# mLSTM phase: full-width tensor-engine operands for the 32-row decode chunk, and start-up loads of the first weights and inputs in halves

A Trainium2 kernel in Tile, reviewed for correctness before it was run.

## The reference

~~~python
import math
import jax, jax.numpy as jnp
from jax import lax
import numpy as np
D_MODEL = 1024
BATCH = 1
SEQ = 1024
DEPTH = 2
DEC_BATCH = 1
DEC_SEQ = 32
PAST_LEN = 256
CHUNK = 64
N_A_LAYERS = DEPTH // 2
N_B_LAYERS = DEPTH - N_A_LAYERS
M_HEADS = 8
M_DV = D_MODEL // M_HEADS
M_DK = M_DV // 2
A_SPLITS = (M_HEADS * M_DK, 2 * M_HEADS * M_DK, 2 * M_HEADS * M_DK + M_HEADS * M_DV,
            2 * M_HEADS * M_DK + 2 * M_HEADS * M_DV, 2 * M_HEADS * M_DK + 2 * M_HEADS * M_DV + M_HEADS)
A_PROJ = 2 * M_HEADS * M_DK + 2 * M_HEADS * M_DV + 2 * M_HEADS
WINDOW = 128
WIN_CHUNKS = WINDOW // CHUNK
N_Q_HEADS = 16
N_KV_HEADS = 2
HEAD_DIM = 64
GROUP = N_Q_HEADS // N_KV_HEADS
D_ATT = N_Q_HEADS * HEAD_DIM
D_FF = ((8 * D_MODEL // 3 + 255) // 256) * 256
DEEPNORM_ALPHA = (2 * DEPTH) ** 0.25
DEEPNORM_BETA = (8 * DEPTH) ** -0.25
LN_EPS = 1e-5
HEAD_NORM_EPS = 1e-6
kernel_name = "yoco_mlstm_swa_sink_alibi_deepnorm_step"
F32 = jnp.float32
def layer_norm(x, g, b):
    xf = x.astype(F32)
    mu = jnp.mean(xf, -1, keepdims=True)
    var = jnp.mean(jnp.square(xf - mu), -1, keepdims=True)
    return ((xf - mu) * lax.rsqrt(var + LN_EPS) * g.astype(F32) + b.astype(F32)).astype(x.dtype)
def swiglu(x, w_gu, w_down):
    g, u = jnp.split(x @ w_gu, 2, axis=-1)
    return (jax.nn.silu(g) * u) @ w_down
def mlstm_chunk(q, k, v, ig, lf, C0, n0, m0):
    L = q.shape[2]
    b = jnp.cumsum(lf, axis=-1)
    causal = jnp.tril(jnp.ones((L, L), bool))
    log_d = jnp.where(causal, b[..., :, None] - b[..., None, :] + ig[..., None, :], -jnp.inf)
    inter = b + m0[..., None]
    m = jnp.maximum(inter, jnp.max(log_d, -1))
    d = jnp.exp(log_d - m[..., None])
    w_inter = jnp.exp(inter - m)
    qk = jnp.einsum('bhtd,bhsd->bhts', q, k) * d
    num = w_inter[..., None] * jnp.einsum('bhtd,bhde->bhte', q, C0) + jnp.einsum('bhts,bhse->bhte', qk, v)
    den = w_inter * jnp.einsum('bhtd,bhd->bht', q, n0) + jnp.sum(qk, -1)
    h = num / jnp.maximum(jnp.abs(den), jnp.exp(-m))[..., None]
    m_new = m[..., -1]
    w_end = jnp.exp(b[..., -1:] - b + ig - m_new[..., None])
    decay = jnp.exp(inter[..., -1] - m_new)
    C_new = decay[..., None, None] * C0 + jnp.einsum('bhs,bhsd,bhse->bhde', w_end, k, v)
    n_new = decay[..., None] * n0 + jnp.einsum('bhs,bhsd->bhd', w_end, k)
    return h, C_new, n_new, m_new
def mlstm_mixer(x, w_in, b_gate, g_norm, w_out, C0, n0, m0):
    B, T, _ = x.shape
    H = M_HEADS
    q, k, v, o, ig, fg = jnp.split(x @ w_in, A_SPLITS, axis=-1)
    heads = lambda a, dd: a.reshape(B, T, H, dd).transpose(0, 2, 1, 3).astype(F32)
    q = heads(q, M_DK)
    k = heads(k, M_DK) * (M_DK ** -0.5)
    v = heads(v, M_DV)
    gates = jnp.concatenate([ig, fg], -1).astype(F32) + b_gate.astype(F32)
    ig = gates[..., :H].transpose(0, 2, 1)
    lf = jax.nn.log_sigmoid(gates[..., H:]).transpose(0, 2, 1)
    L = min(CHUNK, T)
    nc = T // L
    def to_chunks(a):
        return jnp.moveaxis(a.reshape(a.shape[:2] + (nc, L) + a.shape[3:]), 2, 0)
    def step(carry, xs):
        C, n, m = carry
        h, C, n, m = mlstm_chunk(*xs, C, n, m)
        return (C, n, m), h
    (C, n, m), h = lax.scan(step, (C0.astype(F32), n0.astype(F32), m0.astype(F32)),
                            (to_chunks(q), to_chunks(k), to_chunks(v), to_chunks(ig), to_chunks(lf)))
    h = jnp.moveaxis(h, 0, 2).reshape(B, H, T, M_DV).transpose(0, 2, 1, 3)
    h = h * lax.rsqrt(jnp.mean(h * h, -1, keepdims=True) + HEAD_NORM_EPS)
    h = h.reshape(B, T, H * M_DV) * g_norm.astype(F32) * jax.nn.sigmoid(o.astype(F32))
    return h.astype(x.dtype) @ w_out, C, n, m
def alibi_slopes():
    return jnp.exp2(-8.0 * jnp.arange(1, N_Q_HEADS + 1, dtype=F32) / N_Q_HEADS)
def sink_attention(q, k, v, sinks, bias):
    s = jnp.einsum('bcqhgd,bckhd->bchgqk', q, k).astype(F32) * (HEAD_DIM ** -0.5) + bias
    sk = sinks.astype(F32).reshape(N_KV_HEADS, GROUP)[:, :, None, None]
    mx = jnp.maximum(jnp.max(s, -1, keepdims=True), sk)
    p = jnp.exp(s - mx)
    p = p / (jnp.sum(p, -1, keepdims=True) + jnp.exp(sk - mx))
    return jnp.einsum('bchgqk,bckhd->bcqhgd', p.astype(v.dtype), v)
def swa_prompt(x, k, v, w_q, sinks, w_out, slopes):
    B, T, _ = x.shape
    nc = T // CHUNK
    wk = WINDOW + CHUNK
    q = (x @ w_q).reshape(B, nc, CHUNK, N_KV_HEADS, GROUP, HEAD_DIM)
    pad = ((0, 0), (WINDOW, 0), (0, 0), (0, 0))
    kc = jnp.pad(k, pad).reshape(B, nc + WIN_CHUNKS, CHUNK, N_KV_HEADS, HEAD_DIM)
    vc = jnp.pad(v, pad).reshape(B, nc + WIN_CHUNKS, CHUNK, N_KV_HEADS, HEAD_DIM)
    kw = jnp.concatenate([kc[:, j:j + nc] for j in range(WIN_CHUNKS + 1)], axis=2)
    vw = jnp.concatenate([vc[:, j:j + nc] for j in range(WIN_CHUNKS + 1)], axis=2)
    dist = jnp.arange(CHUNK)[:, None] - jnp.arange(wk)[None, :] + WINDOW
    alibi = -slopes.reshape(N_KV_HEADS, GROUP, 1, 1) * jnp.abs(dist).astype(F32)
    key_pos = jnp.arange(nc)[:, None] * CHUNK - WINDOW + jnp.arange(wk)[None, :]
    bias = jnp.where((key_pos >= 0)[:, None, None, None, :], alibi[None], -jnp.inf)[None]
    o = sink_attention(q, kw, vw, sinks, bias)
    return o.reshape(B, T, D_ATT) @ w_out
def swa_sample(x, k_cache, v_cache, k, v, w_q, sinks, w_out, slopes):
    B, T, _ = x.shape
    W = k_cache.shape[1]
    q = (x @ w_q).reshape(B, 1, T, N_KV_HEADS, GROUP, HEAD_DIM)
    kw = jnp.concatenate([k_cache.astype(k.dtype), k], axis=1)[:, None]
    vw = jnp.concatenate([v_cache.astype(v.dtype), v], axis=1)[:, None]
    dist = jnp.arange(T)[:, None] - jnp.arange(W + T)[None, :] + W
    bias = (-slopes.reshape(N_KV_HEADS, GROUP, 1, 1) * jnp.abs(dist).astype(F32))[None, None]
    o = sink_attention(q, kw, vw, sinks, bias)
    return o.reshape(B, T, D_ATT) @ w_out
def trunk(x, C0s, n0s, m0s, k_cache, v_cache, w_in_a, b_gate_a, g_norm_a, w_out_a, w_kv,
          w_q_b, sinks_b, w_out_b, w_gu, w_down, ln_g, ln_b):
    slopes = alibi_slopes()
    Cs, ns, ms = [], [], []
    k_sh = v_sh = None
    for layer in range(DEPTH):
        if layer < N_A_LAYERS:
            mix, C, n, m = mlstm_mixer(x, w_in_a[layer], b_gate_a[layer], g_norm_a[layer], w_out_a[layer],
                                       C0s[layer], n0s[layer], m0s[layer])
            Cs.append(C)
            ns.append(n)
            ms.append(m)
        else:
            if layer == N_A_LAYERS:
                B, T, _ = x.shape
                kv = (x @ w_kv).reshape(B, T, 2, N_KV_HEADS, HEAD_DIM)
                k_sh, v_sh = kv[:, :, 0], kv[:, :, 1]
            j = layer - N_A_LAYERS
            if k_cache is None:
                mix = swa_prompt(x, k_sh, v_sh, w_q_b[j], sinks_b[j], w_out_b[j], slopes)
            else:
                mix = swa_sample(x, k_cache, v_cache, k_sh, v_sh, w_q_b[j], sinks_b[j], w_out_b[j], slopes)
        x = layer_norm(DEEPNORM_ALPHA * x + mix, ln_g[layer, 0], ln_b[layer, 0])
        x = layer_norm(DEEPNORM_ALPHA * x + swiglu(x, w_gu[layer], w_down[layer]), ln_g[layer, 1], ln_b[layer, 1])
    return x, jnp.stack(Cs), jnp.stack(ns), jnp.stack(ms), k_sh, v_sh
def setup_inputs(seed: int = 0) -> dict:
    key = jax.random.key(seed)
    ks = jax.random.split(key, 24)
    nrm = lambda k, shape, scale: jax.random.normal(k, shape, F32) * scale
    win_rows = min(WINDOW, PAST_LEN)
    b_i = nrm(ks[9], (N_A_LAYERS, M_HEADS), 0.1)
    b_f = jnp.linspace(3.0, 6.0, M_HEADS, dtype=F32)[None, :] + nrm(ks[10], (N_A_LAYERS, M_HEADS), 0.1)
    return {
        "x_prompt": nrm(ks[0], (BATCH, SEQ, D_MODEL), 1.0),
        "x_sample": nrm(ks[1], (DEC_BATCH, DEC_SEQ, D_MODEL), 1.0),
        "state_C": nrm(ks[2], (N_A_LAYERS, DEC_BATCH, M_HEADS, M_DK, M_DV), 0.1),
        "state_n": nrm(ks[3], (N_A_LAYERS, DEC_BATCH, M_HEADS, M_DK), 0.3),
        "state_m": nrm(ks[4], (N_A_LAYERS, DEC_BATCH, M_HEADS), 1.0),
        "cache_k": nrm(ks[5], (DEC_BATCH, win_rows, N_KV_HEADS, HEAD_DIM), 1.0),
        "cache_v": nrm(ks[6], (DEC_BATCH, win_rows, N_KV_HEADS, HEAD_DIM), 1.0),
        "w_in_a": nrm(ks[7], (N_A_LAYERS, D_MODEL, A_PROJ), D_MODEL ** -0.5),
        "b_gate_a": jnp.concatenate([b_i, b_f], axis=-1),
        "g_norm_a": 1.0 + nrm(ks[11], (N_A_LAYERS, M_HEADS * M_DV), 0.02),
        "w_out_a": nrm(ks[12], (N_A_LAYERS, M_HEADS * M_DV, D_MODEL), DEEPNORM_BETA * (M_HEADS * M_DV) ** -0.5),
        "w_kv": nrm(ks[13], (D_MODEL, 2 * N_KV_HEADS * HEAD_DIM), D_MODEL ** -0.5),
        "w_q_b": nrm(ks[14], (N_B_LAYERS, D_MODEL, D_ATT), D_MODEL ** -0.5),
        "sinks_b": nrm(ks[15], (N_B_LAYERS, N_Q_HEADS), 0.5),
        "w_out_b": nrm(ks[16], (N_B_LAYERS, D_ATT, D_MODEL), DEEPNORM_BETA * D_ATT ** -0.5),
        "w_gu": nrm(ks[17], (DEPTH, D_MODEL, 2 * D_FF), D_MODEL ** -0.5),
        "w_down": nrm(ks[18], (DEPTH, D_FF, D_MODEL), DEEPNORM_BETA * D_FF ** -0.5),
        "ln_g": 1.0 + nrm(ks[19], (DEPTH, 2, D_MODEL), 0.02),
        "ln_b": nrm(ks[20], (DEPTH, 2, D_MODEL), 0.02),
    }
def reference(x_prompt, x_sample, state_C, state_n, state_m, cache_k, cache_v, w_in_a, b_gate_a, g_norm_a,
              w_out_a, w_kv, w_q_b, sinks_b, w_out_b, w_gu, w_down, ln_g, ln_b):
    B = x_prompt.shape[0]
    C0 = jnp.zeros((N_A_LAYERS, B, M_HEADS, M_DK, M_DV), F32)
    n0 = jnp.zeros((N_A_LAYERS, B, M_HEADS, M_DK), F32)
    m0 = jnp.zeros((N_A_LAYERS, B, M_HEADS), F32)
    y_prompt, p_C, p_n, p_m, p_k, p_v = trunk(x_prompt, C0, n0, m0, None, None, w_in_a, b_gate_a, g_norm_a,
                                              w_out_a, w_kv, w_q_b, sinks_b, w_out_b, w_gu, w_down, ln_g, ln_b)
    y_sample, s_C, s_n, s_m, s_k, s_v = trunk(x_sample, state_C, state_n, state_m, cache_k, cache_v, w_in_a,
                                              b_gate_a, g_norm_a, w_out_a, w_kv, w_q_b, sinks_b, w_out_b,
                                              w_gu, w_down, ln_g, ln_b)
    rows = min(WINDOW, x_prompt.shape[1])
    return (y_prompt, y_sample, p_C, p_n, p_m, p_k[:, -rows:], p_v[:, -rows:], s_C, s_n, s_m, s_k, s_v)
_drawn_inputs = setup_inputs
def setup_inputs(seed=0):
    import zlib
    import numpy as np
    out = dict(_drawn_inputs(seed))
    spreads = {}
    factors = {'g_norm_a': 69.336, 'sinks_b': 8.0, 'cache_k': 2.677}
    for name, (base, spread) in spreads.items():
        noise = np.random.default_rng([zlib.crc32(name.encode()), seed]).standard_normal(out[name].shape)
        drawn = base * np.exp(spread * noise) if base else spread * noise
        out[name] = __import__('jax').numpy.asarray(drawn.astype(out[name].dtype))
    for name, factor in factors.items():
        out[name] = (out[name] * factor).astype(out[name].dtype)
    return out
~~~

## The kernel before

This version passed the check below.

Parts that the change does not touch are left out, as marked.

~~~python
from contextlib import ExitStack
import numpy as np
import concourse.bass as bass
import concourse.tile as tile
from concourse import mybir
from concourse._compat import with_exitstack
F32 = mybir.dt.float32
F32R = mybir.dt.float32r
AF = mybir.ActivationFunctionType
ALU = mybir.AluOpType
PSUM = bass.MemoryType.PSUM
DRAM = bass.MemoryType.DRAM
P = 128
D = 1024
KT = D // P
SEQ = 1024
DEC = 32
T = SEQ + DEC
DEPTH = 2
HEADS = 8
PAIRS = HEADS // 2
DK = 64
DV = 128
QH = 16
HD = 64
D_FF = 2816
FT = D_FF // P
BLOCKS = ((0, 1), (2, 3), (4, 5), (6, 7), (8, 9, 10))
FIRST, TAIL = 2, 4
VISITS = [(0, i) for i in range(FIRST)] + [(1, i) for i in reversed(range(FIRST))]
ALPHA = float((2 * DEPTH) ** 0.25)
LN_EPS = 1e-5
HEAD_NORM_EPS = 1e-6
NEG = -1e30
NG = 2 * HEADS
WD = D + 4 * NG
RAW = 3
SLOTS = 5
GAP_M = (0.6, 1.666, 1.519, 1.5)
GAP_A = 0.46
FEED_W = 1.7
FEED = 2.0
LN_PACE = (
# ... lines 44 to 46 left out
LN_LAG = {(2, 0): 7.0}
RUSH = (3.2, 0.8, 0.6, 2.8, 0.8, 1.0, 0.6)
GRP = ((0, 384), (384, 384), (768, 288))
N4 = T // 4
HALF = T // 2
CH = [(c, c * P, P if c < 8 else DEC, c // 3, (c % 3) * P) for c in range(9)]
# ... lines 53 to 76 left out
def pipeline(seq, stages, order=None):
# ... lines 78 to 81 left out
    while n[-1] < total:
        moved = False
        for i in order or range(len(stages)):
            work, _, lag, pause = stages[i]
            if not can(i) or (i + 1 < len(stages) and n[i] - n[i + 1] > stages[i + 1][2]):
                continue
            if i and n[i - 1] - n[i] <= lag and n[i - 1] < total:
                continue
            item = seq[n[i]]
            work(*item)
# ... lines 92 to 97 left out
class Weights:
    FACTORS = ("a1", "a2", "b2", "s2", "s1", "s3", "s4")
    def __init__(self, nc, pool, units, pairs, on_vector):
        self.nc, self.pool, self.units, self.on_vector = nc, pool, units, on_vector
        self.nload = self.njob = 0
        self.raw, self.parts, self.home, self.live = {}, {}, {}, set()
        self.jobs, self.last = [], {}
        self.wait, self.ahead, self.pause = 0.0, False, FEED_W
        u = 0
        while u < len(units):
            if u in pairs:
                self.jobs += [(u, f) for f in self.FACTORS]
                self.last[u] = self.last[u + 1] = len(self.jobs) - 1
                u += 2
            else:
                self.jobs += [(u, 0), (u, 1)]
                self.last[u] = len(self.jobs) - 1
                u += 1
    def load_to(self, i):
        while self.nload <= i and self.nload < len(self.units):
            u = self.nload
            ap = self.units[u]
            w = ap.shape[-1]
            r = self.pool.tile([P, WD], F32, name=f"wr{u}", tag="wr", bufs=RAW)
            self.nc.sync.dma_start(r[:, :w], ap)
            self.raw[u] = r
            self.nload += 1
    def _source(self, u, f):
        n = self.units[u].shape[-1] // 2
        if f in (0, 1):
            return self.raw[u][:, f * n : (f + 1) * n]
        sub, add = self.nc.vector.tensor_sub, self.nc.vector.tensor_add
        a, b = self.raw[u], self.raw[u + 1]
        a1, a2, b1, b2 = a[:, :n], a[:, n : 2 * n], b[:, :n], b[:, n : 2 * n]
        if f == "b2":
            sub(a1, a1, b1)
        elif f == "s2":
            add(b1, b1, b2)
            sub(b2, b2, a1)
        elif f == "s1":
            sub(a2, a2, b2)
        return {"a1": a1, "a2": a2, "b2": b2, "s1": b1, "s2": b2, "s3": a1, "s4": a2}[f]
    def _next(self):
        if self.njob == len(self.jobs):
            return False
        key = self.jobs[self.njob]
        u, f = key
        if key not in self.home and len(self.live) == SLOTS:
            return False
        if key in self.home and any(self.home.get(k) is self.home[key] for k in self.parts):
            return False
        self.load_to(u if f in (0, 1) else u + 1)
        r = self._source(u, f)
        w = r.shape[-1]
        if key in self.home:
            hi, lo = self.home[key]
        else:
            self.live.add(key)
            hi = self.pool.tile([P, WD // 2], F32R, name=f"wh{u}_{f}", tag="wh", bufs=SLOTS)[:, :w]
            lo = self.pool.tile([P, WD // 2], F32R, name=f"wl{u}_{f}", tag="wl", bufs=SLOTS)[:, :w]
        self.nc.scalar.copy(hi, r)
        eng = self.nc.vector if key in self.on_vector else self.nc.gpsimd
        eng.tensor_sub(lo, r, hi.bitcast(F32))
        self.parts[key] = (hi, lo)
        self.njob += 1
        if f in (1, "s4"):
            del self.raw[u]
            if f == "s4":
                del self.raw[u + 1]
                u += 1
            self.load_to(u + RAW)
        return True
    def split_to(self, i):
# ... lines 171 to 178 left out
    def done(self, u, f=None):
        for k in (0, 1) if f is None else (f,):
            self.parts.pop((u, k))
            self.live.discard((u, k))
# ... lines 183 to 189 left out
def kernel_body(ctx: ExitStack, tc: tile.TileContext, A, O):
# ... lines 191 to 193 left out
    ENG = {"p": nc.gpsimd, "v": nc.vector}
    uid = [0]
    def pool(name, space=None, side=None):
        kw = {}
        if space is not None:
            kw["space"] = space
        if side is not None:
            kw["side"] = side
        return tc.tile_pool(name=name, bufs=1, reuse_waits="tile", **kw)
    def new(p, tag, shape, dt=F32, bufs=1):
        uid[0] += 1
        return p.tile(list(shape), dt, name=f"{tag}_{uid[0]}", tag=tag, bufs=bufs)
    base = ctx.enter_context(pool("base"))
    psd = ctx.enter_context(pool("psd", PSUM))
    dram = ctx.enter_context(tc.tile_pool(name="scr", bufs=1, space=DRAM))
    units, on_vector, pairs = [], set(), set()
    def add(name, idx):
        units.append(A[name][idx] if idx is not None else A[name])
        return len(units) - 1
    def add_pair(name, idx):
# ... lines 214 to 217 left out
    U_Q, U_K, U_V = [], [], []
    for j in range(PAIRS):
        U_Q.append(add("wqk", 2 * j))
        U_K.append(add("wqk", 2 * j + 1))
        v = ("wv", 2 * j - 2) if j else ("wvg", 0)
        U_V.append((add(*v), add(v[0], v[1] + 1)))
    U_O = [add("wo", m) for m in range(8)]
    U_OUT_A = [[add("wout_a", m) for m in range(8)]] * 2
    U_UP, U_DN = [], []
    def add_ffn(layer):
# ... lines 228 to 232 left out
            up[i] = add_pair("gu", 2 * (layer * FT + i))
        for b in range(TAIL):
            dn.append([add_pair("dn", 4 * (layer * TAIL + b) + 2 * j) for j in range(2)])
        dn.append([add("dnt", KT * layer + m) for m in range(KT)])
        on_vector.update((u, 1) for u in dn[TAIL])
        on_vector.update((u, f) for i in range(FIRST) for c in range(2) for u in up[i, c] for f in range(2))
        U_UP.append(up)
        U_DN.append(dn)
    add_ffn(0)
    U_KV, U_QB = [], []
    for _ in range(2):
        U_KV.append([add("wkv", u) for u in range(2)])
        U_QB.append([add("wqb", u) for u in range(4)])
    U_QB[1] += [add("wqb", u) for u in range(4, 8)]
    U_QB[0] += U_QB[1][4:]
    U_OUT_B = [[add("wout_b", u) for u in range(8)] for _ in range(2)]
    add_ffn(1)
    on_vector.update((u, f) for u in U_OUT_A[0] + U_OUT_B[0] + U_OUT_B[1] for f in range(2))
    on_vector.update((u, f) for u in U_Q[:1] for f in range(2))
    W = Weights(nc, base, units, pairs, on_vector)
    wv.feed = W.feed
    ident = base.tile([P, P], F32, name="ident")
    onesm = base.tile([P, P], F32, name="onesm")
    lng = base.tile([P, 4, KT], F32, name="lng")
    lnb = base.tile([P, 4, KT], F32, name="lnb")
    nsink = base.tile([P, QH], F32, name="nsink")
    eps_ln = base.tile([P, 1], F32, name="eps_ln")
    eps_hn = base.tile([P, 1], F32, name="eps_hn")
    nc.gpsimd.memset(onesm[:], 1.0 / D)
    nc.gpsimd.memset(eps_ln[:], LN_EPS)
    nc.gpsimd.memset(eps_hn[:], HEAD_NORM_EPS)
    ACT = base.tile([P, KT, T], F32, name="act")
    SX = base.tile([P, 2, KT, T], F32R, name="sx")
    def views(t):
        return [[t[:, k, t0 : t0 + n] for t0, n in GRP] for k in range(KT)]
    act, sxh, sxl = views(ACT), views(SX[:, 0]), views(SX[:, 1])
    act_g = [ACT[:, :, t0 : t0 + n] for t0, n in GRP]
    scr = dram.tile([P, KT, T], F32, name="scrx")
    OPS = ("x11", "x21", "t2", "t4", "t1", "t3", "x22")
    hs = {o: dram.tile([P, FT // 2, 2, 2, N4], F32, name=f"hs_{o}") for o in (*OPS, "x12")}
# ... lines 273 to 277 left out
    def gemm(out, lhs, rhs, start=True, stop=True, again=False):
# ... lines 279 to 282 left out
        for k, ((ah, al), (bh, bl)) in enumerate(zip(lhs, rhs)):
            nc.tensor.matmul(out, ah, bh, start=start and k == 0, stop=False, **kw)
            nc.tensor.matmul(out, ah, bl, start=False, stop=False, **kw)
            nc.tensor.matmul(out, al, bh, start=False, stop=stop and k == last, **kw)
            wv.tick(us)
    def psbank():
        return new(psx[1][0], "d", [P, 512], F32, bufs=psx[1][1])
    def psdense(g):
        return psbank()[:, : GRP[g][1]]
    def tiles_of(half):
        hi, lo = half
# ... lines 294 to 303 left out
    def split_act(k, g):
        nc.scalar.copy(sxh[k][g][:], act[k][g][:])
        nc.vector.tensor_sub(sxl[k][g][:], act[k][g][:], sxh[k][g][:].bitcast(F32))
    def group(g):
        return slice(g * N4, (g + 1) * N4)
    QUARTERS = [(group(g), (g % 2, slice(0, N4))) for g in range(4)]
    squared = set()
    def ln_task(z_, lps, grp, li, last, final):
        cols, (c, zs) = grp
        w = cols.stop - cols.start
        rush = final and grp is QUARTERS[2]
        y = RUSH if rush else LN_PACE[li & 1][last]
        acc = z_[:, 0:2, c, zs]
# ... lines 317 to 324 left out
        pm = new(lps, "ln", [P, 512], bufs=3 if li & 1 else 2)[:, :w]
        nc.tensor.matmul(pm, onesm[:], acc[:, 0, :], start=True, stop=True)
        yield y[1]
        for s in range(n + 2):
# ... lines 329 to 332 left out
            if s >= 3:
                (nc.gpsimd if rush or li & 1 and not (last or s & 1) else nc.vector).tensor_add(acc, acc, sq[s - 2])
            yield y[2]
        if not rush:
# ... lines 337 to 339 left out
        for i in range(1 + rush):
            nc.tensor.matmul(pv, onesm[:], acc[:, i, :], start=(i == 0), stop=(i == rush))
        squared.add((li, cols.start // N4))
        yield y[4]
# ... lines 344 to 351 left out
        for s in range(n + 3):
            if s < n:
                eng = nc.gpsimd if rush and s & 1 else nc.vector
                eng.tensor_mul(z2(s), z2(s), rs.unsqueeze(1).broadcast_to([P, 2, w]))
            kk = s - 1
            if 0 <= kk < n:
                for k in (2 * kk, 2 * kk + 1):
                    z, gk, bk = ACT[:, k, cols], lng[:, li, k : k + 1], lnb[:, li, k : k + 1]
                    if rush and k & 1:
                        nc.gpsimd.tensor_scalar(z, z, gk, bk, op0=ALU.mult, op1=ALU.add)
                    elif li & 1 and last and k & 1:
                        nc.vector.tensor_scalar(z, z, gk, bk, op0=ALU.mult, op1=ALU.add)
# ... lines 364 to 374 left out
            if kk >= 0 and not final:
                eng = nc.gpsimd if kk & li & 1 else nc.vector
                eng.tensor_sub(s2(1, kk), z2(kk), s2(0, kk).bitcast(F32))
            yield y[6]
    class LastNorm:
        def __init__(self, z_, lps, grp, li):
            self.cols, (c, zs) = grp
            self.li, self.w = li, self.cols.stop - self.cols.start
            self.buf = lambda i, n=1: z_[:, i : i + n, c, zs] if n > 1 else z_[:, i, c, zs]
            self.bank = lambda: new(lps, "ln", [P, 512], bufs=3)[:, : self.w]
            self.i = -1
            self.centred = False
# ... lines 387 to 389 left out
        def centre(self, k, n=1):
            c = self.pc.unsqueeze(1).broadcast_to([P, n, self.w]) if n > 1 else self.pc
            z = self.z(k, n)
            nc.vector.scalar_tensor_tensor(z, c, float(KT // 2), z, op0=ALU.mult, op1=ALU.subtract)
        def product(self, i, ps):
            if i == 3:
                wv.drain(self.task, lambda: self.centred)
            if i == KT - 1:
                wv.drain(self.task)
# ... lines 399 to 406 left out
        def run(self):
            acc, sq = self.buf(0, 2), [self.buf(2 + 2 * i, 2) for i in range(3)]
            yield 1.2
            self.pc = self.bank()
            nc.tensor.matmul(self.pc, onesm[:], self.buf(10), start=True, stop=True)
            yield 0.6
            self.centre(3)
# ... lines 414 to 423 left out
            nc.scalar.activation(sq[1], self.z(2, 2), AF.Square)
            nc.gpsimd.tensor_add(acc, self.z(0, 2), self.z(2, 2))
            yield 1.0
            nc.vector.tensor_add(sq[0], sq[0], sq[1])
# ... lines 428 to 439 left out
        def end(self, ps):
# ... lines 441 to 443 left out
            last = KT - 1
            nc.tensor.matmul(pm, onesm[:], acc, start=True, stop=False)
            nc.tensor.matmul(pv, onesm[:], q, start=True, stop=False)
            nc.tensor.matmul(pm, onesm[:], self.z(last - 1), start=False, stop=False)
            nc.tensor.matmul(pv, onesm[:], q6, start=False, stop=False)
            nc.vector.tensor_sub(self.z(last), self.z(last), ps)
            nc.tensor.matmul(pm, onesm[:], self.z(last), start=False, stop=True)
            nc.scalar.activation(q7, self.z(last), AF.Square)
            nc.tensor.matmul(pv, onesm[:], q7, start=False, stop=True)
            nc.scalar.activation(d2, pm, AF.Square)
            def shift(p):
# ... lines 455 to 491 left out
            run(g, cols, after)
            if g == 0 and li & 1:
                nc.scalar.preload_act_table_set("natural_log_exp_and_others")
            last = g >= 3
            tasks.append(wv.launch(ln_task(box[0].z, box[0].lnps, QUARTERS[g], li, last, final)))
            box[0].norms = tasks
        return tasks
    ea = ExitStack()
    pa = ea.enter_context(pool("pa"))
    psa = ea.enter_context(pool("psa", PSUM))
    nc.scalar.preload_act_table_set("natural_log_exp_and_others")
    eg = ExitStack()
    gp = eg.enter_context(pool("gates", side="right"))
    warm = new(psa, "T", [P, 512], bufs=2)
    for _ in range(12):
        nc.tensor.matmul(warm[:, :P], onesm[:], onesm[:], start=True, stop=True)
    for g, (t0, n) in enumerate(GRP):
        if g == 0:
            W.load_to(0)
            for k in range(KT):
                nc.sync.dma_start(act[k][g][:], A["x"][:, k, t0 : t0 + n])
            W.load_to(1)
        else:
            for k in range(0, KT, 2):
                nc.sync.dma_start(act_g[g][:, k : k + 2], A["x"][:, k : k + 2, t0 : t0 + n])
        if g == 2:
            W.load_to(2)
        if g == 0:
            gbias = pa.tile([40, 1], F32, name="gbias")
            sm0 = pa.tile([HEADS, 1], F32, name="sm0")
            nc.sync.dma_start(gbias[0:8], A["b_gate"][0:8])
            nc.sync.dma_start(gbias[32:40], A["b_gate"][8:16])
            nc.sync.dma_start(sm0[:], A["state_m"])
            gt = gp.tile([P, 9, NG], F32, name="gt")
            smask = gp.tile([HEADS, 384], F32, name="smask")
            sel = gp.tile([HEADS, PAIRS, P], F32, name="sel")
            cmask = pa.tile([P, P], F32, name="cmask")
            nc.sync.dma_start(smask[:], A["smask"])
            nc.sync.dma_start(ident[:], A["ident"])
    W.split_to(0)
    for g in range(3):
# ... lines 533 to 535 left out
            W.split_to(1)
    nc.sync.dma_start(sel[:], A["sel"])
    nc.sync.dma_start(cmask[:], A["cmask"])
    nc.sync.dma_start(nsink[:], A["sinks"].partition_broadcast(P))
    nc.vector.tensor_scalar_mul(nsink[:], nsink[:], -1.0)
    nc.sync.dma_start(lng[:], A["lng"])
    nc.sync.dma_start(lnb[:], A["lnb"])
    gnorm = pa.tile([P, KT], F32, name="gnorm")
    nc.sync.dma_start(gnorm[:], A["gnorm"])
    nc.vector.tensor_scalar_mul(gnorm[:], gnorm[:], -1.0)
    cols = [pa.tile([P, 3, 96], F32, name=f"cols{g}") for g in range(3)]
    dcol = pa.tile([P, PAIRS, 9], F32, name="dcol")
    dec = pa.tile([HEADS, 9], F32, name="dec")
    scr_m = [dram.tile([HEADS, n], F32, name=f"scrm{g}") for g, (_, n) in enumerate(GRP)]
    scr_w = [dram.tile([HEADS, n], F32, name=f"scrw{g}") for g, (_, n) in enumerate(GRP)]
    qT, kT, vt = {}, {}, {}
    def alloc_pair(j):
        qT[j] = new(pa, "qT", [P, T], bufs=2)
        kT[j] = new(pa, "kT", [P, T], bufs=2)
        vt[j] = new(pa, "vt", [P, 9, 2, DV + 1], bufs=2)
        nc.gpsimd.memset(vt[j][:, :, 0, DV : DV + 1], 1.0)
        nc.gpsimd.memset(vt[j][:, :, 1, DV : DV + 1], 1.0)
    def proj_q(j, g):
        t0, n = GRP[g]
        ps = project(U_Q[j], g)
        nc.scalar.copy(qT[j][:, t0 : t0 + n], ps)
    def proj_k(j, g):
        t0, n = GRP[g]
        ps = project(U_K[j], g)
        nc.vector.tensor_scalar_mul(kT[j][:, t0 : t0 + n], ps, DK ** -0.5)
    def proj_v(j):
        ua, ub = U_V[j]
        parts = [W.get(ua), W.get(ub)]
        m = 256 if j else 256 + NG
        rhs = []
        for k in range(KT):
            hi, lo = parts[k // 4][k % 4 // 2]
            s = slice((k % 2) * m, (k % 2) * m + m)
            rhs.append((hi[:, s], lo[:, s]))
        for c, c0, L, g, off in CH:
            v = vt[j][:L, c, :, 0:DV]
            if L < P:
                ps = psbank()[: 2 * L, :m]
                for k, (wh, wl) in enumerate(rhs):
                    both = xs[:, k]
                    nc.tensor.matmul(ps, both, wh, start=k == 0, stop=False)
                    nc.tensor.matmul(ps, both, wl, start=False, stop=k == KT - 1)
                    wv.tick(2 * (m / 2400.0 + 0.003))
                low = new(pa, "vlow", [DEC, 256 + NG])[:, :m]
                nc.scalar.copy(low, ps[L:])
                parts = [(v, slice(0, 256))] + ([(gt[:L, c, :], slice(256, m))] if j == 0 else [])
                for out, s in parts:
                    a, b = (t[:, s] for t in (ps[:L], low))
                    if out is v:
                        a, b = (t.rearrange("p (h e) -> p h e", h=2) for t in (a, b))
                    nc.vector.tensor_add(out, a, b)
# ... lines 592 to 600 left out
    def gates(g):
        nonlocal prev
        t0, n = GRP[g]
        ps = new(psa, "T", [P, 512], bufs=2)
        for c, c0, L, cg, off in CH:
            if cg == g:
                for i in range(2):
                    nc.tensor.matmul(
                        ps[32 * i : 32 * i + 8, off : off + L],
                        gt[:L, c, 8 * i : 8 * i + 8],
                        ident[:L, :L],
                        start=True,
                        stop=True,
# ... lines 614 to 620 left out
        g3 = new(gp, "g3", [96, 384], bufs=2)
        nc.gpsimd.memset(g3[:], 0.0)
        nc.vector.tensor_scalar_add(ig, ps[0:8, :n], gbias[0:8])
        nc.vector.tensor_scalar_add(f, ps[32:40, :n], gbias[32:40])
# ... lines 625 to 630 left out
        nc.vector.tensor_tensor_scan(b, smask[:, :n], f, 0.0, op0=ALU.mult, op1=ALU.add)
        np_ = min(n, SEQ - t0)
        nc.vector.tensor_tensor_scan(
            m[:, :np_], f[:, :np_], ig[:, :np_], prev if g else 0.0, op0=ALU.add, op1=ALU.max
# ... lines 635 to 647 left out
        nc.scalar.activation(g3[64:72, :n], m, AF.Exp, scale=-1.0)
        for c, c0, L, cg, off in CH:
            if cg != g:
                continue
            end = off + L - 1
            if c == 0:
# ... lines 654 to 661 left out
            nc.scalar.activation(g3[32:40, off : off + L], gg[:, off : off + L], AF.Exp, bias=nm[:, end : end + 1])
            nc.gpsimd.tensor_copy(dec[:, c : c + 1], wi[:, end : end + 1])
            yield 0.6
        nc.sync.dma_start(scr_w[g][:], wi)
# ... lines 666 to 671 left out
    def gate_columns(g, g3):
        for c, c0, L, cg, off in CH:
            if cg == g:
                pt = new(psa, "T", [P, 512], bufs=2)
                nc.tensor.transpose(pt[:L, :96], g3[:96, off : off + L], ident[:96, :96])
                nc.scalar.copy(cols[g][:L, c % 3, :], pt[:L, :96])
                yield 0.8
    def gate_task():
# ... lines 680 to 683 left out
            yield from gates(g)
        yield 4.4
        yield from gate_columns(*late.pop())
        pd = new(psa, "T", [P, 512], bufs=2)
        for j in range(PAIRS):
            nc.tensor.matmul(pd[:, 9 * j : 9 * j + 9], sel[:, j, :], dec[:], start=True, stop=True)
        nc.vector.tensor_copy(dcol[:], pd[:, : 9 * PAIRS].rearrange("p (j c) -> p j c", j=PAIRS))
    xs = pa.tile([P, KT, 2 * DEC], F32R, name="xs")
    for i in range(2):
        nc.gpsimd.tensor_copy(xs[:, :, i * DEC : (i + 1) * DEC], SX[:, i, :, SEQ:])
    mst = {"ready": 0, "done": 0, "v": 0, "go": False}
    prev = None
    late = []
    qz = [pa.tile([P, 2, P], F32, name=f"qz{i}") for i in range(3)]
    qwz = [pa.tile([P, 2, P], F32, name=f"qwz{i}") for i in range(3)]
    for t in qz + qwz:
        nc.gpsimd.memset(t[:], 0.0)
    pa2 = None
    def mlstm(gap):
        S = {}
        state = {}
        def start(j):
            cs = new(pa2, "Cs", [P, DV + 1], bufs=2)
            nc.sync.dma_start(cs[:], A["state_cn"][j])
            state[j, 8] = cs
        def fetch(j, c):
            _, c0, L, g, off = CH[c]
            s = S[j, c] = {}
            nm = s["d"] = new(pa2, "nm", [P, 2, P], bufs=3)
            nc.sync.dma_start(nm[:L, :, :L], scr_m[g][2 * j : 2 * j + 2, off : off + L].partition_broadcast(L))
            if c:
                wi = s["wi"] = new(pa2, "wib", [P, P], bufs=3)
                for h in range(2):
                    nc.sync.dma_start(
                        wi[64 * h : 64 * h + 64, :L], scr_w[g][2 * j + h, off : off + L].partition_broadcast(64)
                    )
        def pre(j, c):
            _, c0, L, g, off = CH[c]
            s = S[j, c]
            nm = s["d"]
            s["q"] = qz[c % 3]
            for h in range(2):
                r = slice(64 * h, 64 * h + 64)
                nc.gpsimd.tensor_copy(s["q"][r, h, :L], qT[j][r, c0 : c0 + L])
            if c:
                wi = s["wi"]
                s["qw"] = qwz[c % 3]
                for h in range(2):
                    r = slice(64 * h, 64 * h + 64)
                    nc.gpsimd.tensor_mul(s["qw"][r, h, :L], qT[j][r, c0 : c0 + L], wi[r, :L])
            nc.gpsimd.tensor_add(nm[:L, :, :L], nm[:L, :, :L], cmask[:L, :L].unsqueeze(1).broadcast_to([L, 2, L]))
            for h in range(2):
                hh = 2 * j + h
                nc.scalar.activation(
                    nm[:L, h, :L], nm[:L, h, :L], AF.Exp, bias=cols[g][:L, c % 3, hh : hh + 1]
                )
        def scores(j, c):
            _, c0, L, g, off = CH[c]
            s = S[j, c]
            ps = new(psa, "S", [P, 2, P])
            nc.tensor.matmul(ps[:L, :, :L], kT[j][:, c0 : c0 + L], s["q"][:, :, :L], start=True, stop=True)
            pt = new(psa, "T", [P, 512], bufs=2)
            nc.tensor.transpose(pt[:L, :P], kT[j][:, c0 : c0 + L], ident[:])
            s["p"] = new(pa2, "p", [P, 2, P], bufs=2)
            nc.vector.tensor_mul(s["p"][:L, :, :L], ps[:L, :, :L], s["d"][:L, :, :L])
            s["k"] = new(pa2, "ks", [P, 2, DK], bufs=2)
            we = cols[g][:L, c % 3, 32 + 2 * j : 34 + 2 * j].unsqueeze(2).broadcast_to([L, 2, DK])
            nc.vector.tensor_mul(s["k"][:L], pt[:L, :P].rearrange("p (h d) -> p h d", h=2), we)
        def values(j, c):
            _, c0, L, g, off = CH[c]
            s = S[j, c]
            C = state.get((j, c))
            ph = new(psa, "H", [P, 2, DV + 1], bufs=2)
            pc = new(psa, "T", [P, 512], bufs=2)
            for h in range(2):
                nc.tensor.matmul(ph[:L, h, :], s["p"][:L, h, :L], vt[j][:L, c, h, :], start=True, stop=C is None)
                if C is not None:
                    nc.tensor.matmul(ph[:L, h, :], s["qw"][:, h, :L], C[:], start=False, stop=True)
            keys = s["k"][:L].rearrange("p h d -> p (h d)")
            nc.tensor.matmul(pc[:, : 2 * (DV + 1)], keys, vt[j][:L, c], start=True, stop=True)
            small = new(pa2, "small", [P, 5, 2], bufs=3)
            enm = cols[g][:L, c % 3, 64 + 2 * j : 66 + 2 * j]
            den = ph[:L, :, DV]
            u, ss, rr = small[:L, 0], small[:L, 1], small[:L, 2]
            nc.vector.tensor_tensor(u, den, enm, op=ALU.max)
            nc.vector.scalar_tensor_tensor(u, den, -1.0, u, op0=ALU.mult, op1=ALU.max)
            nc.vector.reciprocal(u, u)
            Cn = new(pa2, "Cn", [P, DV + 1], bufs=3)
            for h in range(2):
                r = slice(64 * h, 64 * h + 64)
                own = pc[r, h * (DV + 1) : (h + 1) * (DV + 1)]
                if C is None:
                    nc.vector.tensor_copy(Cn[r], own)
                else:
                    nc.vector.scalar_tensor_tensor(
                        Cn[r], C[r], dcol[r, j, c : c + 1], own, op0=ALU.mult, op1=ALU.add
                    )
            if c < 7:
                state[j, c + 1] = Cn
            else:
                s["out"] = Cn
            junk = new(pa2, "junk", [P, DV])
            for h in range(2):
                nc.scalar.activation(
                    junk[:L], ph[:L, h, :DV], AF.Square, scale=u[:, h : h + 1], accum_out=ss[:, h : h + 1]
                )
            hs, tt = small[:L, 3], small[:L, 4]
            nc.scalar.activation(rr, ss, AF.Ln, scale=1.0 / DV, bias=eps_hn[:L])
            nc.scalar.activation(rr, rr, AF.Exp, scale=-0.5)
            nc.vector.tensor_scalar(
                hs, ss, -0.5 / DV, -0.5 * HEAD_NORM_EPS, op0=ALU.mult, op1=ALU.add
            )
            nc.vector.tensor_mul(tt, rr, rr)
            nc.vector.tensor_mul(tt, tt, hs)
            nc.vector.scalar_tensor_tensor(rr, tt, 1.5, rr, op0=ALU.add, op1=ALU.mult)
            nc.vector.tensor_mul(u, u, rr)
            s["h"] = new(pa2, "ht", [P, 2, DV], bufs=2)
            nc.vector.tensor_mul(s["h"][:L], ph[:L, :, :DV], u.unsqueeze(2).broadcast_to([L, 2, DV]))
        def place(j, c):
            _, c0, L, g, off = CH[c]
            s = S.pop((j, c))
            pt = new(psa, "T", [P, 512], bufs=2)
            for h in range(2):
                nc.tensor.transpose(pt[:, h * P : h * P + L], s["h"][:L, h, :], ident[:L, :L])
            nc.scalar.copy(act[2 * j][g][:, off : off + L], pt[:, :L])
            nc.vector.tensor_copy(act[2 * j + 1][g][:, off : off + L], pt[:, P : P + L])
            if "out" in s:
                k, Cn = "p" if c == 7 else "s", s["out"]
                nc.sync.dma_start(O[k + "_C"][2 * DK * j : 2 * DK * (j + 1), :], Cn[:, :DV])
                nc.sync.dma_start(O[k + "_n"][2 * DK * j : 2 * DK * (j + 1), :], Cn[:, DV : DV + 1])
        def first(j, c):
            if c == 0:
                start(j)
            fetch(j, c)
        def last(j, c):
            place(j, c)
            mst["done"] += c == 8
        yield from pipeline(
            [(j, c) for j in range(PAIRS) for c in range(9)],
            [
                (first, lambda j, c: True, 0, 0),
                (pre, lambda j, c: mst["go"] and mst["ready"] > j, 1, 0),
                (scores, lambda j, c: True, 1, gap),
                (values, lambda j, c: mst["v"] > 9 * j + c, 1, gap),
                (last, lambda j, c: True, 1, gap),
            ],
        )
    def begin():
        nonlocal pa2, task
        wv.drain(gtask)
        eg.close()
        pa2 = ea.enter_context(pool("pa2"))
        for f in range(2):
            home = [new(pa2, f"oh{i}", [P, D // 2], F32R, bufs=2)[:] for i in range(2)]
            W.home.update({(u, f): home for u in [*U_Q[2:], U_O[0]]})
        task = wv.launch(mlstm(GAP_M))
        wv.launch(go())
# ... lines 841 to 844 left out
    for j in range(PAIRS):
        if j > 1:
            wv.drain(task, lambda: mst["done"] >= j - 1)
        alloc_pair(j)
        if j:
            for g in range(3):
                proj_q(j, g)
            W.done(U_Q[j])
            for g in range(3):
                proj_k(j, g)
            W.done(U_K[j])
        else:
            for g in range(3):
# ... lines 858 to 860 left out
                if g == 2:
                    W.done(U_Q[j])
                    W.split_to(U_V[0][1])
                proj_k(j, g)
# ... lines 865 to 872 left out
    def proj_o(m, g, release):
        n = GRP[g][1]
        ps = project(U_O[m], g)
        if release:
# ... lines 877 to 879 left out
        def gate():
# ... lines 881 to 887 left out
            nc.vector.scalar_tensor_tensor(t, t, 2.0, r, op0=ALU.subtract, op1=ALU.mult)
            h = act[m][g]
            nc.vector.scalar_tensor_tensor(h, h, gnorm[:, m : m + 1], t, op0=ALU.mult, op1=ALU.mult)
            gated.add((m, g))
# ... lines 892 to 906 left out
    def seven(E):
        H = KT // 2
        def natural(k0, par):
            return lambda c: SX[:, :, k0 : k0 + H, (2 * c + par) * N4 : (2 * c + par + 1) * N4]
        def extra(i):
            return lambda c: E[:, :, H * i : H * (i + 1), c * N4 : (c + 1) * N4]
        X = {"x11": natural(0, 0), "x21": natural(H, 0), "x22": natural(H, 1), "t1": natural(0, 1)}
        X.update((o, extra(i)) for i, o in enumerate(("t2", "t3", "t4")))
        return X
    def sums(lx, li, c, bufs, pause):
        X, H = seven(lx.E), KT // 2
# ... lines 918 to 952 left out
    def scratch(i, n):
        return [new(pa2, tag, [P, 384], bufs=2)[:, :n] for tag in ("sg", "sr")]
    for m in range(6):
        wv.drain(task, lambda: mst["done"] > m // 2)
        for g in range(3):
            last_gate = proj_o(m, g, g == 2)
    wv.drain(task)
    wv.drain(last_gate)
    gn = base.tile([P, KT], F32, name="gn")
    nc.gpsimd.tensor_copy(gn[:], gnorm[:])
    gnorm = gn
    lx = Mixer(ea.close, U_OUT_A[0][:6])
# ... lines 965 to 967 left out
    def mixed_parts(src, free, mixed, pauses):
        for g in range(3):
            t0, n = GRP[g]
            while not free(g):
                yield 0.3
            for k in range(KT):
# ... lines 974 to 976 left out
                if g == 0:
                    nc.sync.dma_start(act[k][g], src[:, k, t0 : t0 + n])
                elif k % 4 == 3:
                    nc.sync.dma_start(act_g[g][:, k - 3 : k + 1], src[:, k - 3 : k + 1, t0 : t0 + n])
                yield pauses[g]
            nparts[0] += 1
# ... lines 983 to 985 left out
    parts = wv.launch(
        mixed_parts(A["x"], lambda g: owed[0] > g, lambda k, g: (k, g) in gated, (1.6, 1.4, 1.4))
    )
    for g in range(3):
# ... lines 990 to 1028 left out
    def ffn(layer, li, tasks, lx, final):
        Z, E = lx.z, lx.E
        up, dn = U_UP[layer], U_DN[layer]
        H = KT // 2
        AB = slice(0, 2)
# ... lines 1034 to 1036 left out
        X = seven(E)
# ... lines 1038 to 1296 left out
    psS = [psb0.tile([P, 512], F32, name=f"psS{h}") for h in range(2)]
    KC = T + P
    KH = [pb.tile([P, KC], F32R, name=f"KH{g}") for g in range(2)]
    KL = [pb.tile([P, KC], F32R, name=f"KL{g}") for g in range(2)]
    VR = pb.tile([P, 10, 2, 2, HD], F32R, name="VR")
    vT = act[KT - 1]
    Q = {}
    def k_part(src, c0, n):
        dst = slice(c0, c0 + n)
        nc.scalar.copy(KH[0][:, dst], src)
        nc.vector.tensor_sub(KL[0][:, dst], src, KH[0][:, dst].bitcast(F32))
    def k_spread(c0, n):
        dst = slice(c0, c0 + n)
        one, two = slice(0, 64), slice(64, 128)
# ... lines 1311 to 1358 left out
    B = {}
# ... lines 1360 to 1401 left out
    def attention(gap):
        S = {}
# ... lines 1404 to 1447 left out
        def turn(j, b):
# ... lines 1449 to 1459 left out
            for i, nk in cuts:
                nc.scalar.copy(hi[:nk, i, :, :R], pt[:nk, i, :, :R])
                nc.vector.tensor_sub(lo[:nk, i, :, :R], pt[:nk, i, :, :R], hi[:nk, i, :, :R].bitcast(F32))
        def values(j, b):
            _, t0, R, g, off = CH[b]
            s = S[j, b]
# ... lines 1466 to 1496 left out
    QG = [(j, 0) for j in range(4)] + [(j, g) for j in range(4) for g in (1, 2)]
# ... lines 1498 to 1618 left out
_OUTS = {
# ... lines 1620 to 1631 left out
def kernel(**inputs):
# ... lines 1633 to 1636 left out
    ins = {
        n[3:]: nc.dram_tensor(n, v.shape, mybir.dt.from_np(v.dtype), kind="ExternalInput").ap()
        for n, v in arrays.items()
    }
    outs = {n: nc.dram_tensor(f"out_{n}", s, F32, kind="ExternalOutput").ap() for n, s in _OUTS.items()}
# ... lines 1642 to 1663 left out
~~~

## The change

The 32-row decode chunk of each head pair is run through the tensor engine with the same 128×128 operand shapes as the prompt chunks. To allow that, `kT` is padded with zero columns, row 32 and up of `vt[:, 8]` is zeroed, and chunk 8 gets its own zero-padded tiles `p8`, `k8` and `h8`. At start-up, weight units 0 and 1 are loaded in two halves. The halves of unit 0 are interleaved with the four x tiles each one multiplies, and one more early weight split moves from GpSimd to the vector engine.

~~~diff
--- before.py
+++ after.py
@@ -112,17 +112,23 @@
             else:
                 self.jobs += [(u, 0), (u, 1)]
                 self.last[u] = len(self.jobs) - 1
                 u += 1
-    def load_to(self, i):
+    def load_to(self, i, part=None):
         while self.nload <= i and self.nload < len(self.units):
             u = self.nload
             ap = self.units[u]
             w = ap.shape[-1]
             r = self.pool.tile([P, WD], F32, name=f"wr{u}", tag="wr", bufs=RAW)
-            self.nc.sync.dma_start(r[:, :w], ap)
             self.raw[u] = r
             self.nload += 1
+            if part is None:
+                self.nc.sync.dma_start(r[:, :w], ap)
+                continue
+            for h in range(2):
+                c = slice(h * w // 2, (h + 1) * w // 2)
+                self.nc.sync.dma_start(r[:, c], ap[:, c])
+                part(h)
     def _source(self, u, f):
         n = self.units[u].shape[-1] // 2
         if f in (0, 1):
             return self.raw[u][:, f * n : (f + 1) * n]
@@ -247,9 +253,9 @@
     U_QB[0] += U_QB[1][4:]
     U_OUT_B = [[add("wout_b", u) for u in range(8)] for _ in range(2)]
     add_ffn(1)
     on_vector.update((u, f) for u in U_OUT_A[0] + U_OUT_B[0] + U_OUT_B[1] for f in range(2))
-    on_vector.update((u, f) for u in U_Q[:1] for f in range(2))
+    on_vector.update([(0, 0), (0, 1), (1, 0)])
     W = Weights(nc, base, units, pairs, on_vector)
     wv.feed = W.feed
     ident = base.tile([P, P], F32, name="ident")
     onesm = base.tile([P, P], F32, name="onesm")
@@ -506,12 +512,13 @@
     for _ in range(12):
         nc.tensor.matmul(warm[:, :P], onesm[:], onesm[:], start=True, stop=True)
     for g, (t0, n) in enumerate(GRP):
         if g == 0:
-            W.load_to(0)
-            for k in range(KT):
-                nc.sync.dma_start(act[k][g][:], A["x"][:, k, t0 : t0 + n])
-            W.load_to(1)
+            def inputs(h):
+                for k in range(4 * h, 4 * h + 4):
+                    nc.sync.dma_start(act[k][0][:], A["x"][:, k, : GRP[0][1]])
+            W.load_to(0, inputs)
+            W.load_to(1, lambda h: None)
         else:
             for k in range(0, KT, 2):
                 nc.sync.dma_start(act_g[g][:, k : k + 2], A["x"][:, k : k + 2, t0 : t0 + n])
         if g == 2:
@@ -550,10 +557,12 @@
     scr_w = [dram.tile([HEADS, n], F32, name=f"scrw{g}") for g, (_, n) in enumerate(GRP)]
     qT, kT, vt = {}, {}, {}
     def alloc_pair(j):
         qT[j] = new(pa, "qT", [P, T], bufs=2)
-        kT[j] = new(pa, "kT", [P, T], bufs=2)
+        kT[j] = new(pa, "kT", [P, SEQ + P], bufs=2)
         vt[j] = new(pa, "vt", [P, 9, 2, DV + 1], bufs=2)
+        nc.gpsimd.memset(kT[j][:, T:], 0.0)
+        nc.gpsimd.memset(vt[j][:, 8], 0.0)
         nc.gpsimd.memset(vt[j][:, :, 0, DV : DV + 1], 1.0)
         nc.gpsimd.memset(vt[j][:, :, 1, DV : DV + 1], 1.0)
     def proj_q(j, g):
         t0, n = GRP[g]
@@ -698,8 +707,11 @@
     qwz = [pa.tile([P, 2, P], F32, name=f"qwz{i}") for i in range(3)]
     for t in qz + qwz:
         nc.gpsimd.memset(t[:], 0.0)
     pa2 = None
+    wide = {tag: pa.tile([P, 2, n], F32, name=tag) for tag, n in (("p8", P), ("k8", DK), ("h8", DV))}
+    for t in wide.values():
+        nc.gpsimd.memset(t[:], 0.0)
     def mlstm(gap):
         S = {}
         state = {}
         def start(j):
@@ -740,14 +752,14 @@
         def scores(j, c):
             _, c0, L, g, off = CH[c]
             s = S[j, c]
             ps = new(psa, "S", [P, 2, P])
-            nc.tensor.matmul(ps[:L, :, :L], kT[j][:, c0 : c0 + L], s["q"][:, :, :L], start=True, stop=True)
+            nc.tensor.matmul(ps[:, :, :L], kT[j][:, c0 : c0 + P], s["q"][:, :, :L], start=True, stop=True)
             pt = new(psa, "T", [P, 512], bufs=2)
-            nc.tensor.transpose(pt[:L, :P], kT[j][:, c0 : c0 + L], ident[:])
-            s["p"] = new(pa2, "p", [P, 2, P], bufs=2)
+            nc.tensor.transpose(pt[:, :P], kT[j][:, c0 : c0 + P], ident[:])
+            s["p"] = new(pa2, "p", [P, 2, P], bufs=2) if c < 8 else wide["p8"]
             nc.vector.tensor_mul(s["p"][:L, :, :L], ps[:L, :, :L], s["d"][:L, :, :L])
-            s["k"] = new(pa2, "ks", [P, 2, DK], bufs=2)
+            s["k"] = new(pa2, "ks", [P, 2, DK], bufs=2) if c < 8 else wide["k8"]
             we = cols[g][:L, c % 3, 32 + 2 * j : 34 + 2 * j].unsqueeze(2).broadcast_to([L, 2, DK])
             nc.vector.tensor_mul(s["k"][:L], pt[:L, :P].rearrange("p (h d) -> p h d", h=2), we)
         def values(j, c):
             _, c0, L, g, off = CH[c]
@@ -755,13 +767,13 @@
             C = state.get((j, c))
             ph = new(psa, "H", [P, 2, DV + 1], bufs=2)
             pc = new(psa, "T", [P, 512], bufs=2)
             for h in range(2):
-                nc.tensor.matmul(ph[:L, h, :], s["p"][:L, h, :L], vt[j][:L, c, h, :], start=True, stop=C is None)
+                nc.tensor.matmul(ph[:, h, :], s["p"][:, h, :], vt[j][:, c, h, :], start=True, stop=C is None)
                 if C is not None:
-                    nc.tensor.matmul(ph[:L, h, :], s["qw"][:, h, :L], C[:], start=False, stop=True)
-            keys = s["k"][:L].rearrange("p h d -> p (h d)")
-            nc.tensor.matmul(pc[:, : 2 * (DV + 1)], keys, vt[j][:L, c], start=True, stop=True)
+                    nc.tensor.matmul(ph[:, h, :], s["qw"][:, h, :], C[:], start=False, stop=True)
+            keys = s["k"][:].rearrange("p h d -> p (h d)")
+            nc.tensor.matmul(pc[:, : 2 * (DV + 1)], keys, vt[j][:, c], start=True, stop=True)
             small = new(pa2, "small", [P, 5, 2], bufs=3)
             enm = cols[g][:L, c % 3, 64 + 2 * j : 66 + 2 * j]
             den = ph[:L, :, DV]
             u, ss, rr = small[:L, 0], small[:L, 1], small[:L, 2]
@@ -796,16 +808,16 @@
             nc.vector.tensor_mul(tt, rr, rr)
             nc.vector.tensor_mul(tt, tt, hs)
             nc.vector.scalar_tensor_tensor(rr, tt, 1.5, rr, op0=ALU.add, op1=ALU.mult)
             nc.vector.tensor_mul(u, u, rr)
-            s["h"] = new(pa2, "ht", [P, 2, DV], bufs=2)
+            s["h"] = new(pa2, "ht", [P, 2, DV], bufs=2) if c < 8 else wide["h8"]
             nc.vector.tensor_mul(s["h"][:L], ph[:L, :, :DV], u.unsqueeze(2).broadcast_to([L, 2, DV]))
         def place(j, c):
             _, c0, L, g, off = CH[c]
             s = S.pop((j, c))
             pt = new(psa, "T", [P, 512], bufs=2)
             for h in range(2):
-                nc.tensor.transpose(pt[:, h * P : h * P + L], s["h"][:L, h, :], ident[:L, :L])
+                nc.tensor.transpose(pt[:, h * P : (h + 1) * P], s["h"][:, h, :], ident[:])
             nc.scalar.copy(act[2 * j][g][:, off : off + L], pt[:, :L])
             nc.vector.tensor_copy(act[2 * j + 1][g][:, off : off + L], pt[:, P : P + L])
             if "out" in s:
                 k, Cn = "p" if c == 7 else "s", s["out"]
~~~

## The check

The check is the build for the chip, then a run in the instruction-level simulator with its race detector on. The run must end, and the outputs must be finite and agree with the reference within bounds. The ways it can end:

A. it passes
B. a data race: two accesses to the same memory (SBUF, PSUM or DRAM) that nothing orders, a PSUM bank conflict among them
C. a semaphore race: a wait that different increments can meet, or an increment or clear that is not ordered with a wait and can change what the wait sees
D. deadlock or hang: instructions wait on each other for ever, whether the build finds the cycle, the simulator stops, or the run times out
E. NaN or inf turns up in an output or on the way
F. wrong values: finite, but they differ from the reference by more than the check allows
G. a read of memory that was never written or still holds another tile's data, or an access out of bounds
H. the build refuses the kernel: no space, an operand or instruction that the hardware rules do not allow, or a check of the builder such as low-precision accumulation
I. the chip stops the program with an error

## The review, before the run

**Uninitialised or stale bytes in chunk 8.** This is the main risk, because matmuls that read 32 rows or columns now read 128.
- `kT[j][:, c0 : c0 + P]` covers columns 1024 to 1151 of a tile that is `SEQ + P` = 1152 wide. `proj_k` with g=2 writes 768 to 1055. `memset(kT[j][:, T:], 0.0)` writes 1056 to 1151 on every `alloc_pair`, so a reused slot is covered too.
- `vt[j][:, 8]` is zeroed on all partitions, then the ones columns are set, then `proj_v` writes rows 0 to 31. The order is right. Rows 32 and up hold 0 with a 1 in column `DV`.
- `p8`, `k8` and `h8` are zeroed whole and only ever written at `[:L]`, with `p8` also limited to `:L` columns. The padding stays zero for all four pairs, and the ones in rows 32 and up are multiplied by zero. `pc` and the output state are therefore unchanged.
- `s["qw"][:, h, :]` is not zero beyond column 31. For c=8 it is `qwz[2]`, which still holds chunk 5 in columns 32 to 127. Those are stationary columns, so they affect only rows 32 to 127 of `ph`. Every reader uses `ph[:L]`. The bytes are finite and initialised by the `qz + qwz` memset.
- For c<8, L is 128 and every changed slice equals the old one.

**PSUM.** `ph[:, h, :]` opens with start=True, and the `qw` product adds to the same columns and partitions. Head 1 starts after head 0's group has ended, as before. The Trainium skill's PSUM page says such a start clears the bits of the bank in every written quadrant. That is now four quadrants instead of one, but the bank holds only this tile. The `pt` outputs of 128 and 256 columns fit `[P, 512]`. Reads remain `ps[:L, :, :L]`, `pt[:L, :P]`, `pt[:, :L]` and `pt[:, P : P + L]`.

**Single-buffered tiles.** `p8` and `k8` are written in `scores(j, 8)` and read in `values(j, 8)`. `h8` is written in `values` and read in `place`. The next writer is nine items later, while stage lag is 1. Tile orders the write after the read. `qwz[2]` is next written three items later by `pre(j+1, 2)`, the same distance as from c=5 to c=8.

**Slots and deadlock.** The first write of `kT[j]` is now a GpSimd memset. For j≥2 it needs the slot of `kT[j-2]`. `wv.drain(task, lambda: mst["done"] >= j - 1)` has already emitted every reader of that tile, and `vt` already followed this pattern. No cycle was found.

**Loads.** In `load_to`, `h * w // 2` gives 0, w/2 and w, which tile the unit exactly and match the halves taken by `_source`. `inputs(0)` and `inputs(1)` cover k=0..3 and 4..7 of group 0. `ap` is 2-D: it is the slice `A[name][idx]`, which the old code copied to `r[:, :w]`. Later calls leave `part` as None and take the old path. Tile generates the waits.

**`on_vector`.** `U_Q[0]` is unit 0 and `U_K[0]` is unit 1. Moving (1, 0) to the vector engine changes only the issuer of one `tensor_sub`. Its slot is fresh, so nothing there can wait in a ring.

**Numerics.** Only exact zeros are added to the sums.

**Space deserves the least trust.** `kT` grows by 2×384 B and the new tiles take 1024+512+1024 B, 3328 B per partition in all.
- Visible tiles come to about 137.6 kB in `base`, 52.4 kB in `pa` and 27.5 kB in `pa2`, so about 217.5 kB.
- The skill's SBUF page gives 229376 B active and about 212992 B after the DMA scratch.
- By the same count the earlier version needed about 214.2 kB and built, so the limit in force must lie above the smaller figure. Against the full size about 11.8 kB remain.
- The `gates` pool on the right side coexists with the larger `pa`, and part of its contents is not shown. This stays open but is probably fine.

Chances: A 83%, B 2%, C 1%, D 2%, E 1%, F 2%, G 2%, H 6%, I 1%.

Forecast: A

## The result

The version passed the check. It also gave the right result on a Trainium2 chip.

## Which parts matter

Each of these was run through the same check:

- the change without its part at lines 122 to 251 (from `self.nc.sync.dma_start(r[:, :w], ap)`) of the kernel before: read memory that it had not written, or went out of bounds ("RuntimeError: Attempt to read data for sbuf tensor act_75 (id: 13) accessed memory that's uninitialized")
- the change without its part at lines 510 to 556 (from `W.load_to(0)`) of the kernel before: was refused by the build ("IndexError: slice (Some(1024), Some(1152), None) for dimension 1 is out of range [0, 1056] for [128, 1056] /   line 70, in _step: t[1] += next(t[0]) /   line 830, in mlstm: yield from pipeline(")
- the change without its part at lines 744 to 763 (from `nc.tensor.matmul(ps[:L, :, :L], kT[j][:, c0 : c0 + L], s["q"][:, :, :L`) of the kernel before: passed the check

## Why

The version passed the simulator check and gave the right result on a chip. The places that could have broken are the padded operands of chunk 8, the callback that loads x, and space.

**kT.** `scores` reads `kT[j][:, c0 : c0 + P]`. For c=8 that is columns 1024 to 1151.
- The tile is now `SEQ + P` = 1152 wide. The run with lines 510 to 556 reverted was refused with "slice (Some(1024), Some(1152), None) for dimension 1 is out of range [0, 1056]", so the wider tile is required.
- `proj_k` writes up to column 1055 and `nc.gpsimd.memset(kT[j][:, T:], 0.0)` writes the rest. The memset is issued in every `alloc_pair`, so a second-round slot is covered as well.
- As the stationary operand, the extra columns reach only rows 32 to 127 of `ps` and `pt`, and the readers take `ps[:L, :, :L]` and `pt[:L, :P]`. Without the memset the likely failure is an uninitialised read (not run).

**p8, k8 and vt.** Rows 32 to 127 of these operands lie in the contraction dimension, so their contents do enter the sums.
- `vt[j][:, 8]` is zeroed and then receives ones in column `DV` on all partitions. Rows 32 and up therefore hold a 1 there, which is harmless only because the matching rows of `p8` and `k8` are zero.
- Those tiles are zeroed once by `nc.gpsimd.memset(t[:], 0.0)` and later written only at `[:L]`, so the zeros survive all four pairs.
- Nonzero values in rows 32 and up of `p8` could add to the denominator, and in those of `k8` to the output state. If the memset of `vt[j][:, 8]` came after the memsets of ones, chunk 8 would lose its denominator column (neither run).

**h8.** `place` transposes all 128 rows and copies out `pt[:, :L]` and `pt[:, P : P + L]`. The padding rows are zero, so what is transposed is finite.

**qw.** At c=8, `s["qw"]` is `qwz[2]`, with chunk 5 still in columns 32 to 127. These are stationary columns, so they reach only rows of `ph` past `L`, and `den` and the other readers use `ph[:L]`.

**Accumulation.** The two heads share one PSUM tile. The loop finishes head 0's product with `C[:]` before head 1's start=True matmul. Starting both heads first would let the second clear the first's accumulate bits (not run).

**Start-up loads.** At start-up, group 0 of x is now loaded only through `part(h)` with `inputs`, which covers k=0..3 and then k=4..7.
- With lines 122 to 251 reverted, the run failed with "sbuf tensor act_75 (id: 13) accessed memory that's uninitialized". That fits a `load_to` that never calls its callback.
- The bounds `h * w // 2` and `(h + 1) * w // 2` cover each unit without gap or overlap.

**Space.** The build accepted the kernel. The remaining margin is not shown.

**What the evidence does not settle.** The run with lines 744 to 763 reverted also passed. The wide shapes in `scores` and `values` are thus not needed for correct results. No run removes one memset alone, so the account of each padding rests on reading the code. No timing is given.

## On a chip

Little is left open on correctness, since the result reports that this version also gave the right result on a Trainium2 chip. The skill's PSUM page says that `has_written` state persists from the previous kernel, but each accumulation group shown in `values` opens with start=True, so it does not depend on that state. Whether the wider operands and split loads save time is shown nowhere.

## The review in hindsight

The review forecast a pass, which is right. The deciding step was sorting the padding by how each operand is used. It closed the contraction rows with "`p8`, `k8` and `h8` are zeroed whole and only ever written at `[:L]`", and dismissed the stale columns of `qwz[2]` because "they affect only rows 32 to 127 of `ph`". It also saw that the ones left in `vt` rows 32 and up are cancelled by zero rows.

It checked the two places that the partial reverts show to be necessary: the 1152-column `kT`, and the loads of x through `inputs`.

Its open doubt was space, with 6% on H. The build settled that, though the byte totals in the review are its own count and no output confirms them.

One small gap: for `kT` it listed who writes the padding but did not say that this padding only has to be initialised with finite values. Its products land in rows that nobody reads, unlike the rows of `p8` and `k8`, whose zeros enter the sums.

## What to carry to other kernels

When a partial tile is widened to full operand shape, sort each padded region by role. Outside transposes, contraction rows must be zero on one side and finite on the other, while extra stationary columns reach extra output rows, which should go unread and whose quadrants of the bank should hold no other open accumulation group. Check that the allocation was widened along with the slice: here the wide slice on the old tile was refused by the build. When loads move into a callback, confirm that the callee really calls it and that the calls cover every tile; without that part, the run read uninitialised memory.
